# A change to a kernel

A Trainium2 kernel in Tile. Each change is traced through the code before it is run; then its result is given, and at the end why.

## The inputs

From the reference program:

~~~python
D_MODEL = 1024
BATCH = 1
SEQ = 1024
DEPTH = 1
CTX_LEN = 256
GRID_W = 64
GLA_HEADS = 4
GLA_DK = 128
GLA_DV = 256
GLA_KW = GLA_HEADS * GLA_DK
GLA_VW = GLA_HEADS * GLA_DV
GATE_RANK = 16
GATE_NORM = 16.0
CHUNK = 64
ROPE_BASE = 10000.0
POOL_WINDOWS = (2, 4, 8, 16)
POOL_GROUPS = 4
POOL_W = D_MODEL
POOL_GW = POOL_W // POOL_GROUPS
EPS = 1e-6
IN_SPLITS = (GLA_KW, GLA_KW, GLA_VW, GLA_VW, GATE_RANK, GATE_RANK, POOL_W, POOL_W, D_MODEL, D_MODEL)
D_IN = 2 * GLA_KW + 2 * GLA_VW + 2 * GATE_RANK + 2 * POOL_W + 2 * D_MODEL
kernel_name = "hybrid_gla_pool_prefix_dit"
_drawn_inputs = setup_inputs
def setup_inputs(seed: int = 0) -> dict:
    key = jax.random.key(seed)
    ks = jax.random.split(key, 24)
    f32 = jnp.float32
    nrm = lambda k, s, sc: jax.random.normal(k, s, f32) * sc
    return {
        "x": nrm(ks[0], (BATCH, SEQ, D_MODEL), 1.0),
        "c": nrm(ks[1], (BATCH, D_MODEL), 1.0),
        "ctx": nrm(ks[2], (BATCH, CTX_LEN, D_MODEL), 1.0),
        "c_ctx": nrm(ks[3], (D_MODEL,), 1.0),
        "w_mod": nrm(ks[4], (DEPTH, D_MODEL, 3 * D_MODEL), D_MODEL ** -0.5),
        "b_mod": nrm(ks[5], (DEPTH, 3 * D_MODEL), 0.01),
        "norm_g": 1.0 + nrm(ks[6], (DEPTH, D_MODEL), 0.1),
        "w_in": nrm(ks[7], (DEPTH, D_MODEL, D_IN), D_MODEL ** -0.5),
        "w_gate_up_f": nrm(ks[8], (DEPTH, GATE_RANK, GLA_KW), GATE_RANK ** -0.5),
        "b_gate_f": jax.random.uniform(ks[9], (DEPTH, GLA_KW), f32, 1.0, 5.0),
        "w_gate_up_b": nrm(ks[10], (DEPTH, GATE_RANK, GLA_KW), GATE_RANK ** -0.5),
        "b_gate_b": jax.random.uniform(ks[11], (DEPTH, GLA_KW), f32, 1.0, 5.0),
        "gla_norm_g": 1.0 + nrm(ks[12], (DEPTH, GLA_DV), 0.1),
        "w_pool": nrm(ks[13], (DEPTH, POOL_GROUPS, POOL_GW, POOL_GW), POOL_GW ** -0.5),
        "pool_scale": 1.0 + nrm(ks[14], (DEPTH, POOL_W), 0.1),
        "w_branch_a": nrm(ks[15], (DEPTH, GLA_VW, D_MODEL), GLA_VW ** -0.5),
        "w_branch_b": nrm(ks[16], (DEPTH, POOL_W, D_MODEL), POOL_W ** -0.5),
        "w_out": nrm(ks[17], (DEPTH, D_MODEL, D_MODEL), D_MODEL ** -0.5),
        "final_norm_g": 1.0 + nrm(ks[18], (D_MODEL,), 0.1),
    }
def setup_inputs(seed=0):
    import zlib
    import numpy as np
    out = dict(_drawn_inputs(seed))
    spreads = {}
    factors = {'b_mod': 4.914}
    for name, (base, spread) in spreads.items():
        noise = np.random.default_rng([zlib.crc32(name.encode()), seed]).standard_normal(out[name].shape)
        drawn = base * np.exp(spread * noise) if base else spread * noise
        out[name] = __import__('jax').numpy.asarray(drawn.astype(out[name].dtype))
    for name, factor in factors.items():
        out[name] = (out[name] * factor).astype(out[name].dtype)
    return out
~~~

## The kernel

This version passes the check below. Parts that the changes do not touch are left out, as marked.

~~~python
from contextlib import ExitStack
import numpy as np
import concourse.bass as bass
import concourse.tile as tile
from concourse import mybir
from concourse._compat import with_exitstack
F32 = mybir.dt.float32
F32R = mybir.dt.float32r
U8 = mybir.dt.uint8
AF = mybir.ActivationFunctionType
ALU = mybir.AluOpType
P = 128
D = 1024
KT = D // P
L = 1024
LC = 256
NH = 4
HALF = 512
CPH = HALF // P
INV_NORM = 1.0 / 16.0
EPS = 1e-6
LEVELS = (64, 32, 16, 8, 4, 2, 1)
WINDOWS = (2, 4, 8, 16)
PAD = 8
O_Q, O_K, O_V, O_ZA, O_LR, O_UB, O_ZB, O_GA, O_GB = 0, 512, 1024, 2048, 3072, 3104, 4128, 5152, 6176
R_C, R_CC, R_BSH, R_BSC, R_NG, R_PS, R_BF, R_BB, R_GG, N_ROWS = 0, 8, 16, 24, 32, 40, 48, 52, 56, 58
C_ID, C_ONE, C_M, C_CNT, N_CONST = 0, 128, 256, 258, 284
BUFS = dict(h=32, wr=2, wh=4, wl=4, z=2, t8=1, lr=4, s2=8, sw=2, v=8, qk=8, bx=2, A=2, kt=2, S=6, S0=4, on=1,
            tb=4, dec=4, r2=4)
BANKS = dict(pj=3, sc=2, o=1, st=1, tr=1)
@with_exitstack
def hybrid_kernel(ctx: ExitStack, tc: tile.TileContext, x, ctx_in, rows, w_mod, b_gate_row,
                  w_in, w_up_f, w_up_b, w_pool, w_a, w_b, w_out, fin_g, consts, masks, rope, out):
    nc = tc.nc
    sb = ctx.enter_context(tc.tile_pool(name="sb", bufs=1))
    ps = ctx.enter_context(tc.tile_pool(name="ps", bufs=1, space=bass.MemoryType.PSUM))
    dr = ctx.enter_context(tc.tile_pool(name="dr", bufs=1, space=bass.MemoryType.DRAM))
    n_tiles = [0]
    def T(tag, shape, dt=F32):
        n_tiles[0] += 1
        return sb.tile(shape, dt, name=f"{tag}_{n_tiles[0]}", tag=tag, bufs=BUFS[tag])
    def PT(tag):
        n_tiles[0] += 1
        return ps.tile([P, HALF], F32, name=f"p{tag}_{n_tiles[0]}", tag=tag, bufs=BANKS[tag])
    def const(name, shape, dt=F32):
        return sb.tile(shape, dt, name=name)
    def act(out, in_, func=AF.Copy, **kw):
        return nc.scalar.activation(out, in_, func, **kw)
    def tt(out, a, b, op):
        return nc.vector.tensor_tensor(out=out, in0=a, in1=b, op=op)
    def ts(out, a, s1, op0, s2=None, op1=None):
        if op1 is None:
            return nc.vector.tensor_scalar(out=out, in0=a, scalar1=s1, scalar2=None, op0=op0)
        return nc.vector.tensor_scalar(out=out, in0=a, scalar1=s1, scalar2=s2, op0=op0, op1=op1)
    def stt(out, a, s, b, op0, op1):
        return nc.vector.scalar_tensor_tensor(out=out, in0=a, scalar=s, in1=b, op0=op0, op1=op1)
    def mm(out, lhsT, rhs, start, stop):
        return nc.tensor.matmul(out, lhsT=lhsT, rhs=rhs, start=start, stop=stop)
    def load(out, in_):
        return nc.sync.dma_start(out=out, in_=in_)
    def split(hi, lo, src):
        act(hi, src)
        tt(lo, src, hi.bitcast(F32), ALU.subtract)
    def chunks(ap, n=P):
        return ap.rearrange("p (c n) -> p c n", n=n)
    cst = const("cst", [P, N_CONST])
    load(cst, consts)
    ident = cst[:, C_ID:C_ID + P]
    ones = cst[:, C_ONE:C_ONE + P]
    m_lo = cst[:, C_M:C_M + 1]
    m_sgn = cst[:, C_M + 1:C_M + 2]
    rows_sb = T("on", [N_ROWS, P])
    load(rows_sb, rows)
    cols = const("cols", [P, N_ROWS])
    pcol = PT("tr")
    nc.tensor.transpose(pcol[:, :N_ROWS], rows_sb, ident[:N_ROWS, :N_ROWS])
    silc = const("silc", [P, KT, 2])
    act(silc.rearrange("p k s -> p s k"), chunks(pcol[:, R_C:R_C + 16], KT), AF.Silu)
    act(cols, pcol[:, :N_ROWS])
    b1 = const("b1", [P, KT])
    ts(b1, cols[:, R_BSC:R_BSC + KT], 1.0, ALU.add)
    mhalf = const("mhalf", [P, 1])
    nc.vector.memset(mhalf, -0.5)
    msk = const("msk", [P, len(LEVELS), P], U8)
    pow_in = const("pow_in", [P, 10])
    rstd0 = const("rstd0", [P, 10])
    ssq = const("ssq", [P, 10, 2])
    junk = T("A", [P, HALF])
    xs = [None] * 10
    def load_x(t, tags):
        src = ctx_in[t * P:(t + 1) * P] if t < 2 else x[(t - 2) * P:(t - 1) * P]
        xs[t] = [T(tags[dh], [P, HALF]) for dh in range(2)]
        for dh in range(2):
            load(xs[t][dh], src[:, dh * HALF:(dh + 1) * HALF])
    def normalise(t):
        for dh in range(2):
            act(junk, xs[t][dh], AF.Square, accum_out=ssq[:, t, dh:dh + 1])
        tt(pow_in[:, t:t + 1], ssq[:, t, 0:1], ssq[:, t, 1:2], ALU.add)
        ts(pow_in[:, t:t + 1], pow_in[:, t:t + 1], 1.0 / D, ALU.mult, EPS, ALU.add)
        nc.gpsimd.tensor_tensor(out=rstd0[:, t:t + 1], in0=pow_in[:, t:t + 1], in1=mhalf, op=ALU.pow)
        for dh in range(2):
            ts(xs[t][dh], xs[t][dh], rstd0[:, t:t + 1], ALU.mult)
    def load_half(g):
        for t in range(4):
            load_x(2 + g * 4 + t, [("v", "qk")[g]] * 2)
        for t in range(4):
            normalise(2 + g * 4 + t)
    def low_rank_weights():
        wraw = T("wr", [P, KT, 32])
        load(wraw, w_in[:, O_LR:O_LR + 32].rearrange("(k p) n -> p k n", p=P))
        wlh, wll = T("wh", [P, KT, 32], F32R), T("wl", [P, KT, 32], F32R)
        split(wlh, wll, wraw)
        wlr = T("z", [P, KT, 2, 2, 2, 16], F32R)
        for d in range(2):
            for part, srcw in enumerate((wlh, wll)):
                for rep in range(2):
                    act(wlr[:, :, d, part, rep, :], srcw[:, :, d * 16:(d + 1) * 16].bitcast(F32))
        wup = T("wr", [P, HALF])
        for rep in range(4):
            load(wup[rep * 16:(rep + 1) * 16], w_up_f)
            load(wup[64 + rep * 16:64 + (rep + 1) * 16], w_up_b)
        wup_hi, wup_lo = T("lr", [P, HALF], F32R), T("lr", [P, HALF], F32R)
        split(wup_hi, wup_lo, wup)
        return wlr, wup_hi, wup_lo
    sA = const("sA", [P, KT, 2])
    shA = const("shA", [P, KT, 2])
    pmt = PT("o")
    sil4 = const("sil4", [P, KT, 4])
    nc.gpsimd.memset(sil4, 0.0)
    act(sil4[:, :, 0:2], silc)
    cs4 = const("cs4", [P, KT, 4], F32R)
    split(cs4[:, :, 0:2], cs4[:, :, 2:4], silc)
    for b in range(4):
        s_, half_ = b % 2, b // 2
        c0 = s_ * D + half_ * HALF
        pm = PT("st" if b % 2 else "tr")
        if b == 2:
            wlr, wup_hi, wup_lo = low_rank_weights()
            for t in range(2):
                load_x(t, ["S0", "S0"])
            for t in range(2):
                normalise(t)
        for kt in range(KT):
            w = T("h", [P, HALF])
            load(w, w_mod[kt * P:(kt + 1) * P, c0:c0 + HALF])
            if kt % 2 == 0:
                mm(pm[:4], sil4[:, kt, :], w, kt == 0, kt == KT - 1)
                continue
            hi, lo = T("wh", [P, HALF], F32R), T("wl", [P, HALF], F32R)
            split(hi, lo, w)
            mm(pm[:4], cs4[:, kt, :], hi, kt == 0, False)
            mm(pm[:4], cs4[:, kt, :], lo, False, kt == KT - 1)
        mrow = T("on", [4, HALF])
        act(mrow, pm[:4])
        for i in range(4):
            nc.tensor.transpose(pmt[:, b * 16 + i * 4:b * 16 + i * 4 + 4], mrow[:, i * P:(i + 1) * P], ident[:4, :4])
        mv = chunks(pmt[:, b * 16:b * 16 + 16], 4)
        ks = slice(half_ * 4, half_ * 4 + 4)
        col4 = lambda ap: chunks(ap, 1).to_broadcast([P, 4, 2])
        if s_ == 0:
            tt(shA[:, ks, :], mv[:, :, 2:4], col4(cols[:, R_BSH + half_ * 4:R_BSH + half_ * 4 + 4]), ALU.add)
            tt(shA[:, ks, :], shA[:, ks, :], mv[:, :, 0:2], ALU.add)
        else:
            tt(sA[:, ks, :], mv[:, :, 2:4], col4(b1[:, ks]), ALU.add)
            tt(sA[:, ks, :], sA[:, ks, :], mv[:, :, 0:2], ALU.add)
            tt(sA[:, ks, :], sA[:, ks, :], col4(cols[:, R_NG + half_ * 4:R_NG + half_ * 4 + 4]), ALU.mult)
    def modulate(kt, t0, n, c, ptag):
        pt = PT(ptag)
        for i in range(n // P):
            nc.tensor.transpose(pt[:, i * P:(i + 1) * P],
                                xs[t0 + i][kt // 4][:, (kt % 4) * P:(kt % 4 + 1) * P], ident)
        return pt[:, :n], sA[:, kt, c:c + 1], shA[:, kt, c:c + 1]
    hc = [None] * KT
    for kt in range(KT):
        if kt % 2 == 0:
            hc2 = T("s2", [P, 2, LC])
        hc[kt] = hc2[:, kt % 2, :]
        pt, sc_c, sh_c = modulate(kt, 0, LC, 1, "pj" if kt % 2 else "sc")
        act(hc[kt], pt, AF.Identity, scale=sc_c, bias=sh_c)
    hH = [[None] * KT for _ in range(2)]
    hL = [[None] * KT for _ in range(2)]
    def latent_half(g):
        for kt in range(KT):
            hH[g][kt], hL[g][kt] = T("h", [P, HALF], F32R), T("h", [P, HALF], F32R)
            pt, sc_c, sh_c = modulate(kt, 2 + g * 4, HALF, 0, "sc")
            hf = T("kt", [P, HALF])
            if kt % 2:
                act(hf, pt, AF.Identity, scale=sc_c, bias=sh_c)
                act(hH[g][kt], hf)
            else:
                act(hH[g][kt], pt, AF.Identity, scale=sc_c, bias=sh_c)
                ts(hf, pt, sc_c, ALU.mult, sh_c, ALU.add)
            tt(hL[g][kt], hf, hH[g][kt].bitcast(F32), ALU.subtract)
    def wslot(src, shape, col_scale=None):
        _, nk, n = shape
        per = HALF // n
        parts = []
        with tc.high_priority():
            raw = T("wr", shape)
            load(raw, src)
            if col_scale is not None:
                tt(raw, raw, col_scale.rearrange("p (k n) -> p k n", k=1).to_broadcast(shape), ALU.mult)
            for k0 in range(0, nk, per):
                kn = min(per, nk - k0)
                hi, lo = T("wh", [P, kn, n], F32R), T("wl", [P, kn, n], F32R)
                split(hi, lo, raw[:, k0:k0 + kn, :])
                parts += [(hi[:, i, :], lo[:, i, :]) for i in range(kn)]
        return parts
    def wcols(w, c0, n=P):
        return w[:, c0:c0 + n].rearrange("(k p) n -> p k n", p=P)
    def wquad(w, c0, col_scale=None):
        parts = []
        for kh in range(2):
            src = w[kh * HALF:(kh + 1) * HALF, c0:c0 + 256]
            parts += wslot(src.rearrange("(k p) n -> p k n", p=P), [P, 4, 256], col_scale)
        return parts
    def proj_t(w, rhs_hi, rhs_lo, n):
        pt = PT("pj")
        nk = len(w)
        for k in range(nk):
            whi, wlo = w[k]
            mm(pt[:, :n], whi, rhs_hi[k], k == 0, False)
            mm(pt[:, :n], whi, rhs_lo[k], False, False)
            mm(pt[:, :n], wlo, rhs_hi[k], False, k == nk - 1)
        return pt
    def proj_n(w, lhs_hi, lhs_lo, tok):
        pt = PT("pj")
        for k in range(KT):
            whi, wlo = w[k]
            mm(pt[:, :256], lhs_hi[k][:, tok], whi, k == 0, False)
            mm(pt[:, :256], lhs_hi[k][:, tok], wlo, False, False)
            mm(pt[:, :256], lhs_lo[k][:, tok], whi, False, k == KT - 1)
        return pt
    R = [None] * 3
    def low_rank(seg, rh, rl):
        n = LC if seg == 0 else HALF
        pt = PT("pj")
        for k in range(KT):
            wl_k = wlr[:, k].rearrange("p d a r n -> p (d a r n)")
            if seg == 0:
                mm(pt[:, :n], wl_k.bitcast(F32), rh[k], k == 0, k == KT - 1)
            else:
                mm(pt[:, :n], wl_k, rh[k], k == 0, False)
                mm(pt[:, :n], wl_k, rl[k], False, k == KT - 1)
        hi_t, t_t = T("sw", [P, HALF], F32R), T("sw", [P, HALF])
        act(hi_t[:, :n], pt[:, :n])
        act(t_t[:, :n], pt[:, :n], scale=m_lo)
        R[seg] = T("lr", [P, HALF], F32R)
        stt(R[seg][:, :n], hi_t[:, :n].bitcast(F32), m_sgn, t_t[:, :n], ALU.mult, ALU.add)
    def gate_in(pt, h, d, seg, n):
        rr = R[seg][64 * d:64 * d + 64, :n]
        for i, w in enumerate((wup_hi, wup_lo)):
            mm(pt, w[64 * d:64 * d + 64, h * P:(h + 1) * P], rr, i == 0, i == 1)
        return cols[:, R_BF + 4 * d + h:R_BF + 4 * d + h + 1]
    def scan(out, src, init):
        nc.vector.tensor_tensor_scan(out=out, data0=ones[:, :out.shape[-1]], data1=src, initial=init,
                                     op0=ALU.mult, op1=ALU.add)
    S0 = [None] * NH
    def ctx_gates():
        e = T("t8", [P, NH, 2, LC])
        xm = [T("bx", [P, 2, 2, LC]) for _ in range(2)]
        for h in range(NH):
            pt = PT("o")
            for d in range(2):
                pd = pt[:, d * LC:(d + 1) * LC]
                bcol = gate_in(pd, h, d, 0, LC)
                act(e[:, h, d, :], pd, AF.Abs, bias=bcol)
                ts(xm[h // 2][:, h % 2, d, :], pd, bcol, ALU.add, 0.0, ALU.min)
        act(e, e, AF.Exp, scale=-1.0)
        act(e, e, AF.Ln, bias=1.0)
        for h in range(NH):
            ls = xm[h // 2][:, h % 2]
            tt(ls, ls, e[:, h], ALU.subtract)
            for c in range(2):
                c0, c1 = c * P, (c + 1) * P
                scan(e[:, h, 0, c0:c1], ls[:, 0, c0:c1], e[:, h, 0, c0 - 1:c0] if c else 0.0)
            scan(e[:, h, 1, 1:P], ls[:, 1, 0:P - 1], 0.0)
            scan(e[:, h, 1, P:LC], ls[:, 1, P - 1:LC - 1], e[:, h, 1, P - 1:P])
        nc.gpsimd.memset(e[:, :, 1, 0:1], 0.0)
        return e
    def transpose_k(src, tag):
        pt = PT("tr")
        for i in range(CPH):
            nc.tensor.transpose(pt[:, i * P:(i + 1) * P], src[:, i * P:(i + 1) * P], ident)
        kT = T(tag, [P, CPH, P])
        act(kT, chunks(pt))
        return kT
    def ctx_weights(src, shape):
        n_ctx[0] += 1
        w = T("z" if n_ctx[0] % 3 == 2 else "wr", shape)
        load(w, src)
        return w
    n_ctx = [0]
    def ctx_proj(h):
        wk = ctx_weights(wcols(w_in, O_K + h * P), [P, KT, P])
        pc = PT("pj")
        for k in range(KT):
            mm(pc[:, :LC], wk[:, k, :], hc[k], k == 0, k == KT - 1)
        kc = T("s2", [P, LC])
        act(kc, pc[:, :LC])
        vc = T("S", [P, 2, 256])
        pv = chunks(PT("pj"), 256)
        wv = []
        for kh in range(2):
            src = w_in[kh * HALF:(kh + 1) * HALF, O_V + h * 256:O_V + (h + 1) * 256]
            wv.append(ctx_weights(src.rearrange("(k p) n -> p k n", p=P), [P, 4, 256]))
        for t in range(2):
            for k in range(KT):
                mm(pv[:, t, :], hc[k][:, t * P:(t + 1) * P], wv[k // 4][:, k % 4, :], k == 0, k == KT - 1)
        act(vc, pv)
        return kc, vc
    def ctx_state(h, kc, vc):
        bc, xc = e_ctx[:, h, 0, :], e_ctx[:, h, 1, :]
        kk = T("bx", [P, 2, LC])
        tt(kk[:, 0, :], bc[:, LC - 1:LC].to_broadcast([P, LC]), bc, ALU.subtract)
        act(kk[:, 0, :], kk[:, 0, :], AF.Exp, scale=INV_NORM)
        act(kk[:, 1, :], xc, AF.Exp, scale=INV_NORM)
        tt(kk, kk, kc.rearrange("p (d n) -> p d n", d=1).to_broadcast([P, 2, LC]), ALU.mult)
        kT = transpose_k(kk.rearrange("p d n -> p (d n)"), "on")
        pt = PT("st")
        for d in range(2):
            for c in range(2):
                mm(pt[:, d * 256:(d + 1) * 256], kT[:, d * 2 + c, :], vc[:, c, :], c == 0, c == 1)
        S0[h] = T("S0", [P, 2, 256])
        act(S0[h], chunks(pt, 256))
    def rope_apply(pt, hf, scale):
        q = T("qk", [P, HALF])
        act(q, pt, scale=scale)
        sw = T("sw", [P, HALF])
        for a in range(2):
            for b in range(2):
                o = a * 64 + b * 32
                i = a * 64 + (1 - b) * 32
                load(sw[o:o + 32], q[i:i + 32])
        sl = slice(hf * HALF, (hf + 1) * HALF)
        tt(q, q, cosT[:, sl], ALU.mult)
        tt(sw, sw, sinT[:, sl], ALU.mult)
        tt(q, q, sw, ALU.add)
        return q
    def head_proj(h):
        st = {"q": [None, None], "k": [None, None], "v": []}
        wv = wquad(w_in, O_V + h * 256)
        for t in range(8):
            if t % 2 == 0:
                vt = T("v", [P, 2, 256])
            pt = proj_n(wv, hH[t // CPH], hL[t // CPH], slice((t % CPH) * P, (t % CPH + 1) * P))
            act(vt[:, t % 2, :], pt[:, :256])
            st["v"].append(vt[:, t % 2, :])
        wk = wslot(wcols(w_in, O_K + h * P), [P, KT, P])
        for hf in range(2):
            st["k"][hf] = rope_apply(proj_t(wk, hH[hf], hL[hf], HALF), hf, 1.0)
        wq = wslot(wcols(w_in, O_Q + h * P), [P, KT, P])
        for hf in range(2):
            st["q"][hf] = rope_apply(proj_t(wq, hH[hf], hL[hf], HALF), hf, float(P) ** -0.5)
        return st
    def gates(h):
        e, xm, tb = [None, None], [None, None], [None, None]
        for hf in (1, 0):
            e[hf] = T("bx", [P, 2, HALF])
            xm[hf] = [T("s2", [P, HALF]) for _ in range(2)]
            for d in range(2):
                pt = PT("pj")
                bcol = gate_in(pt, h, d, hf + 1, HALF)
                act(e[hf][:, d, :], pt, AF.Abs, bias=bcol)
                ts(xm[hf][d], pt, bcol, ALU.add, 0.0, ALU.min)
        for hf in (1, 0):
            act(e[hf], e[hf], AF.Exp, scale=-1.0)
        for hf in (1, 0):
            act(e[hf], e[hf], AF.Ln, bias=1.0)
        for hf in (1, 0):
            for d in range(2):
                tt(xm[hf][d], xm[hf][d], e[hf][:, d, :], ALU.subtract)
            bt, xt = e[hf][:, 0, :], e[hf][:, 1, :]
            for c in range(CPH):
                c0, c1 = c * P, (c + 1) * P
                scan(xt[:, c0 + 1:c1], xm[hf][1][:, c0:c1 - 1], 0.0)
                scan(bt[:, c0:c1], xm[hf][0][:, c0:c1], 0.0)
            nc.gpsimd.memset(chunks(xt)[:, :, 0:1], 0.0)
            tb[hf] = T("tb", [P, CPH])
            tt(tb[hf], chunks(xt)[:, :, P - 1], chunks(xm[hf][1])[:, :, P - 1], ALU.add)
        return [t[:, 0, :] for t in e], [t[:, 1, :] for t in e], tb
    def scaled_exp(dst, src, k):
        act(dst, src, AF.Exp, scale=INV_NORM)
        tt(dst, dst, k, ALU.mult)
    def level_scores(hl, li, A, q, k, B, X):
        nb = HALF // (2 * hl)
        Bv, Xv = chunks(B, 2 * hl), chunks(X, 2 * hl)
        bm = Bv[:, :, hl - 1:hl].to_broadcast([P, nb, hl])
        xm = Xv[:, :, hl:hl + 1].to_broadcast([P, nb, hl])
        eq = T("s2", [P, HALF])
        eqv = chunks(eq, 2 * hl)
        tt(eqv[:, :, hl:], Bv[:, :, hl:], bm, ALU.subtract)
        tt(eqv[:, :, :hl], xm, Xv[:, :, :hl], ALU.subtract)
        scaled_exp(eq, eq, q)
        ek = k
        if hl > 1:
            ek = T("s2", [P, HALF])
            ekv = chunks(ek, 2 * hl)
            tt(ekv[:, :, :hl], bm, Bv[:, :, :hl], ALU.subtract)
            tt(ekv[:, :, hl:], Xv[:, :, hl:], xm, ALU.subtract)
            scaled_exp(ek, ek, k)
        pl = PT("sc")
        for c in range(CPH):
            cs = slice(c * P, (c + 1) * P)
            mm(pl[:, cs], ek[:, cs], eq[:, cs], True, True)
        nc.vector.copy_predicated(A, msk[:, li:li + 1, :].to_broadcast([P, CPH, P]), chunks(pl))
    def gla(h, st):
        q, k, v = st["q"], st["k"], st["v"]
        B, X, TB = gates(h)
        wz = [wslot(wcols(w_in, O_ZA + h * 256 + m * P), [P, KT, P]) for m in range(2)]
        ga = [T("z", [P, L + 2 * PAD]) for _ in range(2)]
        for m in range(2):
            for hf in range(2):
                act(ga[m][:, hf * HALF:(hf + 1) * HALF], proj_t(wz[m], hH[hf], hL[hf], HALF))
            act(ga[m][:, :L], ga[m][:, :L], AF.Silu)
        ST = [T("S", [P, 2, 256]) for _ in range(6)]
        slots = [t[:, i, :] for t in ST for i in range(2)]
        Sb = slots[:7] + [S0[h][:, 1, :]]
        Sf = [S0[h][:, 0, :]] + slots[7:11] + slots[:3]
        dec = [None, None]
        for hf in (1, 0):
            dec[hf] = T("dec", [P, 2, CPH])
            act(dec[hf][:, 0, :], chunks(B[hf])[:, :, P - 1], AF.Exp, scale=INV_NORM)
            act(dec[hf][:, 1, :], TB[hf], AF.Exp, scale=INV_NORM)
        for hf in (1, 0):
            kb = T("s2", [P, HALF])
            scaled_exp(kb, X[hf], k[hf])
            kT = transpose_k(kb, "kt")
            for c in range(CPH - 1, -1, -1):
# ... lines 430 to 432 left out
                if c % 2 == 1:
                    pt = chunks(PT("st"), 256)
                mm(pt[:, c % 2, :], kT[:, c, :], v[ch], True, True)
                stt(Sb[ch - 1], Sb[ch], dec[hf][:, 1, c:c + 1], pt[:, c % 2, :], ALU.mult, ALU.add)
        for hf in range(2):
            A = T("A", [P, CPH, P])
            pd = PT("sc")
            for c in range(CPH):
                cs = slice(c * P, (c + 1) * P)
                mm(pd[:, cs], k[hf][:, cs], q[hf][:, cs], True, True)
            stt(A, chunks(pd), 2.0, ident.rearrange("p (c n) -> p c n", c=1).to_broadcast([P, CPH, P]),
                ALU.mult, ALU.mult)
            for li, hl in enumerate(LEVELS):
                level_scores(hl, li, A, q[hf], k[hf], B[hf], X[hf])
# ... lines 447 to 455 left out
            for c in range(CPH):
# ... lines 457 to 459 left out
                if c % 2 == 0:
                    pt = chunks(PT("st"), 256)
                mm(pt[:, c % 2, :], kT[:, c, :], v[ch], True, True)
                stt(Sf[ch + 1], Sf[ch], dec[hf][:, 0, c:c + 1], pt[:, c % 2, :], ALU.mult, ALU.add)
            for cp in range(2):
                po = chunks(PT("o"), 256)
                on = T("on", [P, 2, 256])
                r2 = T("r2", [P, 3, 2])
                for j in range(2):
                    c = cp * 2 + j
                    ch = hf * CPH + c
                    cs = slice(c * P, (c + 1) * P)
                    mm(po[:, j, :], A[:, c, :], v[ch], True, False)
                    mm(po[:, j, :], qf[:, cs], Sf[ch], False, False)
                    mm(po[:, j, :], qb[:, cs], Sb[ch], False, True)
                    act(on[:, j, :], po[:, j, :], AF.Square, accum_out=r2[:, 0, j:j + 1])
                ts(r2[:, 1, :], r2[:, 0, :], 1.0 / 256, ALU.mult, EPS, ALU.add)
                nc.gpsimd.tensor_tensor(out=r2[:, 2, :], in0=r2[:, 1, :], in1=mhalf.to_broadcast([P, 2]), op=ALU.pow)
                for j in range(2):
                    act(on[:, j, :], po[:, j, :], scale=r2[:, 2, j:j + 1])
                ptr = PT("tr")
                for m in range(2):
                    for j in range(2):
                        nc.tensor.transpose(ptr[:, m * 256 + j * P:m * 256 + (j + 1) * P],
                                            on[:, j, m * P:(m + 1) * P], ident)
                for m in range(2):
                    ch = hf * CPH + cp * 2
                    gs = ga[m][:, ch * P:(ch + 2) * P]
                    stt(gs, ptr[:, m * 256:(m + 1) * 256], cols[:, R_GG + m:R_GG + m + 1], gs,
                        ALU.mult, ALU.mult)
        for m in range(2):
            load(ga_dram[2 * h + m], ga[m][:, :L])
    low_rank(0, hc, None)
    kv = [ctx_proj(0)]
    load_half(0)
    e_ctx = ctx_gates()
    latent_half(0)
    load_half(1)
    kv.append(ctx_proj(1))
    low_rank(1, hH[0], hL[0])
    latent_half(1)
    ctx_state(0, *kv[0])
    ctx_state(1, *kv[1])
    kv.append(ctx_proj(2))
    low_rank(2, hH[1], hL[1])
    kv.append(ctx_proj(3))
    ctx_state(2, *kv[2])
    ctx_state(3, *kv[3])
    msk_f = T("t8", [P, len(LEVELS), P])
    load(msk_f, masks)
    nc.vector.tensor_copy(msk, msk_f)
    rope_t = T("t8", [P, 2, L])
    load(rope_t, rope)
    cosT, sinT = rope_t[:, 0, :], rope_t[:, 1, :]
    ga_dram = [dr.tile([P, L], F32, name=f"ga{i}") for i in range(2 * NH)]
    st = head_proj(0)
    for h in range(NH):
        gla(h, st)
        if h + 1 < NH:
            st = head_proj(h + 1)
    def pool_gate(g):
        zb = [[None, None], [None, None]]
        for m in range(2):
            wz = wslot(wcols(w_in, O_ZB + g * 256 + m * P), [P, KT, P])
            for hf in range(2):
                zb[m][hf] = T("qk", [P, HALF])
                act(zb[m][hf], proj_t(wz, hH[hf], hL[hf], HALF), AF.Silu)
        return zb
    OPS = ("R11", "T2", "T3", "T1", "R21", "T4", "R22")
    gb_dram = [{n: dr.tile([P, HALF], F32, name=f"gb{g}_{n}") for n in OPS} for g in range(4)]
    cnt0 = [C_CNT + sum(WINDOWS[:g]) - g for g in range(4)]
    def pool_pad():
        u = T("t8", [P, 2, L + 2 * PAD])
        nc.gpsimd.memset(u[:, :, :PAD], 0.0)
        nc.gpsimd.memset(u[:, :, PAD + L:], 0.0)
        return u
    def pool_u(g):
        u = pool_pad()
        for m in range(2):
            wu = wslot(wcols(w_in, O_UB + g * 256 + m * P), [P, KT, P])
            for hf in range(2):
                act(u[:, m, PAD + hf * HALF:PAD + (hf + 1) * HALF], proj_t(wu, hH[hf], hL[hf], HALF))
        return u
    def pool_diff(g, u):
# ... lines 544 to 553 left out
        sv = s[cur][:, PAD:PAD + L]
        for c0, n, t0 in ((cnt0[g], half, 0), (cnt0[g] + half, half - 1, L - half + 1)):
            if n:
                tt(sv[:, t0:t0 + n], sv[:, t0:t0 + n], cst[:, c0:c0 + n], ALU.mult)
        stt(sv, sv, 1.0 / w, u[:, PAD:PAD + L], ALU.mult, ALU.subtract)
        res = []
        for hf in range(2):
# ... lines 561 to 576 left out
    def pool_mix(g, d, zb):
        wp = wslot(w_pool[g].rearrange("(k p) n -> p k n", p=P), [P, 2, 256])
        for m in range(2):
            kt = 2 * g + m
            wpm = [tuple(t[:, m * P:(m + 1) * P] for t in pair) for pair in wp]
            for hf in range(2):
                pt = proj_t(wpm, [d[i][hf][0] for i in range(2)], [d[i][hf][1] for i in range(2)], HALF)
                z_ = zb[m][hf]
                stt(z_, pt, cols[:, R_PS + kt:R_PS + kt + 1], z_, ALU.mult, ALU.mult)
        block_values(g, zb[0][0], zb[0][1], zb[1][1], zb[1][0])
# ... lines 587 to 602 left out
    def half(ap, hf):
        return ap[:, hf * HALF:(hf + 1) * HALF]
    def f(t):
        return t.bitcast(F32)
    def block_operands(o, val):
        def put(n, v):
            if n not in o:
                o[n] = slot2(tags[n])
                split(*o[n], v)
# ... lines 612 to 622 left out
    def operands_h(g, tags, temps):
        k0, k1 = 2 * g, 2 * g + 1
        o = {"R11": (hH[0][k0], hL[0][k0]), "R21": (hH[0][k1], hL[0][k1]), "R22": (hH[1][k1], hL[1][k1])}
        val = [T(t, [P, HALF]) for t in temps]
        for v, (hf, kt) in zip(val, ((0, k0), (1, k0), (1, k1), (0, k1))):
            tt(v, f(hH[hf][kt]), f(hL[hf][kt]), ALU.add)
        return block_operands(o, val + [tags])
    def operands_dram(src, tags):
        o = {}
        for n in OPS:
            raw = T("qk", [P, HALF])
            load(raw, src[n])
            o[n] = slot2(tags[n])
            split(*o[n], raw)
        return o
    n_pieces = [0]
    piece_tag = ["h"]
    def block_weights(w, c0):
        raw = [T("wr", [P, 4, 256]) for _ in range(2)]
        for j in range(2):
            load(raw[j], w[:, c0:c0 + 256].rearrange("(g j p) n -> j p g n", j=2, p=P)[j])
        (l11, l21), (l12, l22) = [(r[:, :, :P], r[:, :, P:]) for r in raw]
        def piece():
            n_pieces[0] += 1
            th, tl = (("wh", "wl"), ("wh", "wl"), (piece_tag[0],) * 2)[n_pieces[0] % 3]
            return T(th, [P, 4, P], F32R), T(tl, [P, 4, P], F32R)
        res = {}
        def put(n, v):
            res[n] = piece()
            split(*res[n], v)
# ... lines 653 to 665 left out
    PRODUCTS = (("L11", "R11"), ("S2", "T2"), ("S3", "T3"), ("S1", "T1"), ("L12", "R21"), ("L22", "T4"), ("S4", "R22"))
    BANK_CYCLE = ("pj", "sc", "pj", "sc", "pj")
    n_banks = [0]
    def block_product(w, c0, ops, outs, post, by_rows=False, pre=None):
        with tc.high_priority():
            wt = block_weights(w, c0)
# ... lines 672 to 674 left out
        def part(pt, i, g):
            (a_hi, a_lo), (x_hi, x_lo) = wt[PRODUCTS[i][0]], ops[g][PRODUCTS[i][1]]
            mm(pt, a_hi[:, g, :], x_hi, g == 0, False)
            mm(pt, a_hi[:, g, :], x_lo, False, False)
            mm(pt, a_lo[:, g, :], x_hi, False, g == 3)
# ... lines 680 to 715 left out
    order = (3, 2, 1, 0)
    def pool_gate_blocks(g, by_rows=False):
        outs = [[T("qk", [P, HALF]) for _ in range(2)] for _ in range(2)]
        block_product(w_in, O_ZB + g * 256, h_ops, outs,
                      lambda m, hf: act(outs[m][hf], outs[m][hf], AF.Silu), by_rows)
        return outs
    def pool_u_blocks(g, by_rows=False):
        u = pool_pad()
        outs = [[u[:, m, PAD + hf * HALF:PAD + (hf + 1) * HALF] for hf in range(2)] for m in range(2)]
        block_product(w_in, O_UB + g * 256, h_ops, outs, lambda m, hf: None, by_rows)
        return u
    def add_h_ops():
        k = len(h_ops)
        h_ops.append(operands_h(k, {n: t[k] for n, t in h_tags.items()},
                                ("A", "A", "sw", "sw") if k < 3 else ("wh", "wh", "wl", "wl")))
    def out_tiles(tag="s2"):
        return [[T(tag, [P, HALF]) for _ in range(2)] for _ in range(2)]
    sg_dram = [[dr.tile([P, L], F32, name=f"sg{i}_{m}") for m in range(KT)] for i in range(2)]
    def gate_pair(i, mp, tag="s2"):
        outs = out_tiles(tag)
        def post(m, hf):
            act(outs[m][hf], outs[m][hf], AF.Sigmoid)
            load(half(sg_dram[i][2 * mp + m], hf), outs[m][hf])
        block_product(w_in, (O_GB, O_GA)[i] + mp * 256, h_ops, outs, post)
# ... lines 740 to 755 left out
    def release_order(tags):
        return [tags[n][g] for n in OPS for g in range(4)]
    def op_tags(lists):
        return {n: [lists[g][i] for g in range(4)] for i, n in enumerate(OPS)}
# ... lines 760 to 762 left out
    mb_dram = [dr.tile([P, L], F32, name=f"mb{m}") for m in range(KT)]
# ... lines 764 to 766 left out
    def gb_operands(g):
        return operands_dram(gb_dram[g], {n: b_tags[n][g] for n in OPS})
# ... lines 769 to 776 left out
    def pool_out(mp):
        outs, sg = out_tiles(), {}
        def pre():
            for m, hf in ((1, 1), (0, 0), (1, 0), (0, 1)):
                sg[m, hf] = T("qk", [P, HALF])
                load(sg[m, hf], half(sg_dram[0][2 * mp + m], hf))
        def post(m, hf):
            tt(outs[m][hf], outs[m][hf], sg[m, hf], ALU.mult)
            load(half(mb_dram[2 * mp + m], hf), outs[m][hf])
        block_product(w_b, mp * 256, gb_ops, outs, post, mp == 0, pre)
# ... lines 787 to 793 left out
    for kt in range(KT):
        for hf in range(2):
# ... lines 796 to 805 left out
        for hf in range(2):
# ... lines 807 to 826 left out
        for hf in range(2):
# ... lines 828 to 832 left out
        for dh in range(2):
# ... lines 834 to 838 left out
    def finish(t):
        ts(yst[:, t, 1:2], yss[:, t, 3:4], 1.0 / D, ALU.mult, yst[:, t, 0:1], ALU.add)
        nc.gpsimd.tensor_tensor(out=yst[:, t, 2:3], in0=yst[:, t, 1:2], in1=mhalf, op=ALU.pow)
        for dh in range(2):
            act(y[t][dh], y[t][dh], scale=yst[:, t, 2:3])
            load(out[t * P:(t + 1) * P, dh * HALF:(dh + 1) * HALF], y[t][dh])
# ... lines 845 to 867 left out
    c0 = C_CNT
# ... lines 869 to 877 left out
        same = (i[:, None] // (2 * h)) == (i[None, :] // (2 * h))
# ... lines 879 to 892 left out
def kernel(**inputs):
    import concourse.bacc as bacc
    from concourse.bass_utils import run_bass_kernel_spmd
    def get(name):
        return np.ascontiguousarray(inputs[name])
# ... lines 898 to 911 left out
    args = [nc.dram_tensor(n, a.shape, mybir.dt.from_np(a.dtype), kind="ExternalInput").ap()
            for n, a in arrays.items()]
    args.append(nc.dram_tensor("out", (L, D), F32, kind="ExternalOutput").ap())
# ... lines 915 to 919 left out
~~~

## The check

Each version is built for the chip and then run in the instruction-level simulator with its race detector on. The run must end, and the outputs must be finite and agree with the reference within bounds. A version can fail by a data race, a semaphore race, a deadlock, NaN or inf, wrong values, a read of memory that it has not written, or a refusal by the build. The simulator fills memory that was never written with NaN and refuses most reads of bytes that still belong to an earlier tile. Tile gives a tile its slot at its first write; tiles of one tag take their slots in the order in which the code first writes them, while other ready work may be reordered; a deadlock over slots is found when the kernel is built.

## Change 1, to the kernel above

~~~diff
--- before.py
+++ after.py
@@ -1,4 +1,4 @@
-from contextlib import ExitStack
+from contextlib import ExitStack, nullcontext
 import numpy as np
 import concourse.bass as bass
 import concourse.tile as tile
@@ -25,7 +25,7 @@
 O_Q, O_K, O_V, O_ZA, O_LR, O_UB, O_ZB, O_GA, O_GB = 0, 512, 1024, 2048, 3072, 3104, 4128, 5152, 6176
 R_C, R_CC, R_BSH, R_BSC, R_NG, R_PS, R_BF, R_BB, R_GG, N_ROWS = 0, 8, 16, 24, 32, 40, 48, 52, 56, 58
 C_ID, C_ONE, C_M, C_CNT, N_CONST = 0, 128, 256, 258, 284
-BUFS = dict(h=32, wr=2, wh=4, wl=4, z=2, t8=1, lr=4, s2=8, sw=2, v=8, qk=8, bx=2, A=2, kt=2, S=6, S0=4, on=1,
+BUFS = dict(h=32, wr=2, wh=4, wl=4, z=2, t8=1, lr=5, s2=8, sw=2, v=8, qk=8, bx=2, A=2, kt=2, S=6, S0=4, on=1,
             tb=4, dec=4, r2=4)
 BANKS = dict(pj=3, sc=2, o=1, st=1, tr=1)
 @with_exitstack
@@ -87,9 +87,11 @@
     ssq = const("ssq", [P, 10, 2])
     junk = T("A", [P, HALF])
     xs = [None] * 10
-    def load_x(t, tags):
+    def load_x(t):
+        tag = "S0" if t < 2 else "v" if t < 6 else "qk"
+        loaded.append(t)
         src = ctx_in[t * P:(t + 1) * P] if t < 2 else x[(t - 2) * P:(t - 1) * P]
-        xs[t] = [T(tags[dh], [P, HALF]) for dh in range(2)]
+        xs[t] = [T(tag, [P, HALF]) for dh in range(2)]
         for dh in range(2):
             load(xs[t][dh], src[:, dh * HALF:(dh + 1) * HALF])
     def normalise(t):
@@ -100,11 +102,6 @@
         nc.gpsimd.tensor_tensor(out=rstd0[:, t:t + 1], in0=pow_in[:, t:t + 1], in1=mhalf, op=ALU.pow)
         for dh in range(2):
             ts(xs[t][dh], xs[t][dh], rstd0[:, t:t + 1], ALU.mult)
-    def load_half(g):
-        for t in range(4):
-            load_x(2 + g * 4 + t, [("v", "qk")[g]] * 2)
-        for t in range(4):
-            normalise(2 + g * 4 + t)
     def low_rank_weights():
         wraw = T("wr", [P, KT, 32])
         load(wraw, w_in[:, O_LR:O_LR + 32].rearrange("(k p) n -> p k n", p=P))
@@ -130,19 +127,49 @@
     act(sil4[:, :, 0:2], silc)
     cs4 = const("cs4", [P, KT, 4], F32R)
     split(cs4[:, :, 0:2], cs4[:, :, 2:4], silc)
+    def modulate(kt, t0, n, c, ptag):
+        pt = PT(ptag)
+        for i in range(n // P):
+            nc.tensor.transpose(pt[:, i * P:(i + 1) * P],
+                                xs[t0 + i][kt // 4][:, (kt % 4) * P:(kt % 4 + 1) * P], ident)
+        return pt[:, :n], sA[:, kt, c:c + 1], shA[:, kt, c:c + 1]
+    hH = [[None] * KT for _ in range(2)]
+    hL = [[None] * KT for _ in range(2)]
+    def split_rows(kt, t0, n, c, hi, lo):
+        pt, sc_c, sh_c = modulate(kt, t0, n, c, ("sc", "pj")[kt % 2])
+        hf = T("s2", [P, n])
+        if kt % 2:
+            act(hf, pt, AF.Identity, scale=sc_c, bias=sh_c)
+            act(hi, hf)
+        else:
+            act(hi, pt, AF.Identity, scale=sc_c, bias=sh_c)
+            ts(hf, pt, sc_c, ALU.mult, sh_c, ALU.add)
+        tt(lo, hf, hi.bitcast(F32), ALU.subtract)
+    def latent_rows(g, kts):
+        for kt in kts:
+            hH[g][kt], hL[g][kt] = T("h", [P, HALF], F32R), T("h", [P, HALF], F32R)
+            split_rows(kt, 2 + g * 4, HALF, 0, hH[g][kt], hL[g][kt])
+    hcH, hcL = [None] * KT, [None] * KT
+    def context_rows():
+        for kt in range(KT):
+            if kt % 2 == 0:
+                hc2, lc2 = T("S", [P, 2, LC], F32R), T("v", [P, 2, LC], F32R)
+            hcH[kt], hcL[kt] = hc2[:, kt % 2, :], lc2[:, kt % 2, :]
+            split_rows(kt, 0, LC, 1, hcH[kt], hcL[kt])
+    token_tiles = [2, 3, 4, 5, 0, 1, 6, 7, 8, 9]
+    loaded = []
     for b in range(4):
         s_, half_ = b % 2, b // 2
         c0 = s_ * D + half_ * HALF
         pm = PT("st" if b % 2 else "tr")
         if b == 2:
             wlr, wup_hi, wup_lo = low_rank_weights()
-            for t in range(2):
-                load_x(t, ["S0", "S0"])
-            for t in range(2):
-                normalise(t)
         for kt in range(KT):
             w = T("h", [P, HALF])
             load(w, w_mod[kt * P:(kt + 1) * P, c0:c0 + HALF])
+            if kt % 2 == 1 and token_tiles and b * KT + kt in (1, 3, 5, 7, 17, 19, 21, 23, 25, 27):
+                load_x(token_tiles.pop(0))
+                normalise(loaded[-1])
             if kt % 2 == 0:
                 mm(pm[:4], sil4[:, kt, :], w, kt == 0, kt == KT - 1)
                 continue
@@ -164,38 +191,18 @@
             tt(sA[:, ks, :], mv[:, :, 2:4], col4(b1[:, ks]), ALU.add)
             tt(sA[:, ks, :], sA[:, ks, :], mv[:, :, 0:2], ALU.add)
             tt(sA[:, ks, :], sA[:, ks, :], col4(cols[:, R_NG + half_ * 4:R_NG + half_ * 4 + 4]), ALU.mult)
-    def modulate(kt, t0, n, c, ptag):
-        pt = PT(ptag)
-        for i in range(n // P):
-            nc.tensor.transpose(pt[:, i * P:(i + 1) * P],
-                                xs[t0 + i][kt // 4][:, (kt % 4) * P:(kt % 4 + 1) * P], ident)
-        return pt[:, :n], sA[:, kt, c:c + 1], shA[:, kt, c:c + 1]
-    hc = [None] * KT
-    for kt in range(KT):
-        if kt % 2 == 0:
-            hc2 = T("s2", [P, 2, LC])
-        hc[kt] = hc2[:, kt % 2, :]
-        pt, sc_c, sh_c = modulate(kt, 0, LC, 1, "pj" if kt % 2 else "sc")
-        act(hc[kt], pt, AF.Identity, scale=sc_c, bias=sh_c)
-    hH = [[None] * KT for _ in range(2)]
-    hL = [[None] * KT for _ in range(2)]
-    def latent_half(g):
-        for kt in range(KT):
-            hH[g][kt], hL[g][kt] = T("h", [P, HALF], F32R), T("h", [P, HALF], F32R)
-            pt, sc_c, sh_c = modulate(kt, 2 + g * 4, HALF, 0, "sc")
-            hf = T("kt", [P, HALF])
-            if kt % 2:
-                act(hf, pt, AF.Identity, scale=sc_c, bias=sh_c)
-                act(hH[g][kt], hf)
-            else:
-                act(hH[g][kt], pt, AF.Identity, scale=sc_c, bias=sh_c)
-                ts(hf, pt, sc_c, ALU.mult, sh_c, ALU.add)
-            tt(hL[g][kt], hf, hH[g][kt].bitcast(F32), ALU.subtract)
+        if b == 1:
+            latent_rows(0, range(4))
+    for t in token_tiles:
+        load_x(t)
+    for t in token_tiles:
+        normalise(t)
+    ahead = [False]
     def wslot(src, shape, col_scale=None):
         _, nk, n = shape
         per = HALF // n
         parts = []
-        with tc.high_priority():
+        with tc.high_priority() if ahead[0] else nullcontext():
             raw = T("wr", shape)
             load(raw, src)
             if col_scale is not None:
@@ -237,11 +244,8 @@
         pt = PT("pj")
         for k in range(KT):
             wl_k = wlr[:, k].rearrange("p d a r n -> p (d a r n)")
-            if seg == 0:
-                mm(pt[:, :n], wl_k.bitcast(F32), rh[k], k == 0, k == KT - 1)
-            else:
-                mm(pt[:, :n], wl_k, rh[k], k == 0, False)
-                mm(pt[:, :n], wl_k, rl[k], False, k == KT - 1)
+            mm(pt[:, :n], wl_k, rh[k], k == 0, False)
+            mm(pt[:, :n], wl_k, rl[k], False, k == KT - 1)
         hi_t, t_t = T("sw", [P, HALF], F32R), T("sw", [P, HALF])
         act(hi_t[:, :n], pt[:, :n])
         act(t_t[:, :n], pt[:, :n], scale=m_lo)
@@ -257,27 +261,30 @@
                                      op0=ALU.mult, op1=ALU.add)
     S0 = [None] * NH
     def ctx_gates():
-        e = T("t8", [P, NH, 2, LC])
+        e = [T("z", [P, 2, 2, LC]) for _ in range(2)]
         xm = [T("bx", [P, 2, 2, LC]) for _ in range(2)]
         for h in range(NH):
             pt = PT("o")
             for d in range(2):
                 pd = pt[:, d * LC:(d + 1) * LC]
                 bcol = gate_in(pd, h, d, 0, LC)
-                act(e[:, h, d, :], pd, AF.Abs, bias=bcol)
+                act(e[h // 2][:, h % 2, d, :], pd, AF.Abs, bias=bcol)
                 ts(xm[h // 2][:, h % 2, d, :], pd, bcol, ALU.add, 0.0, ALU.min)
-        act(e, e, AF.Exp, scale=-1.0)
-        act(e, e, AF.Ln, bias=1.0)
+        for t in e:
+            act(t, t, AF.Exp, scale=-1.0)
+        for t in e:
+            act(t, t, AF.Ln, bias=1.0)
         for h in range(NH):
-            ls = xm[h // 2][:, h % 2]
-            tt(ls, ls, e[:, h], ALU.subtract)
+            ls, eh = xm[h // 2][:, h % 2], e[h // 2][:, h % 2]
+            tt(ls, ls, eh, ALU.subtract)
             for c in range(2):
                 c0, c1 = c * P, (c + 1) * P
-                scan(e[:, h, 0, c0:c1], ls[:, 0, c0:c1], e[:, h, 0, c0 - 1:c0] if c else 0.0)
-            scan(e[:, h, 1, 1:P], ls[:, 1, 0:P - 1], 0.0)
-            scan(e[:, h, 1, P:LC], ls[:, 1, P - 1:LC - 1], e[:, h, 1, P - 1:P])
-        nc.gpsimd.memset(e[:, :, 1, 0:1], 0.0)
-        return e
+                scan(eh[:, 0, c0:c1], ls[:, 0, c0:c1], eh[:, 0, c0 - 1:c0] if c else 0.0)
+            scan(eh[:, 1, 1:P], ls[:, 1, 0:P - 1], 0.0)
+            scan(eh[:, 1, P:LC], ls[:, 1, P - 1:LC - 1], eh[:, 1, P - 1:P])
+        for t in e:
+            nc.gpsimd.memset(t[:, :, 1, 0:1], 0.0)
+        return [e[h // 2][:, h % 2] for h in range(NH)]
     def transpose_k(src, tag):
         pt = PT("tr")
         for i in range(CPH):
@@ -285,33 +292,22 @@
         kT = T(tag, [P, CPH, P])
         act(kT, chunks(pt))
         return kT
-    def ctx_weights(src, shape):
-        n_ctx[0] += 1
-        w = T("z" if n_ctx[0] % 3 == 2 else "wr", shape)
-        load(w, src)
-        return w
-    n_ctx = [0]
-    def ctx_proj(h):
-        wk = ctx_weights(wcols(w_in, O_K + h * P), [P, KT, P])
-        pc = PT("pj")
-        for k in range(KT):
-            mm(pc[:, :LC], wk[:, k, :], hc[k], k == 0, k == KT - 1)
+    def ctx_k(wk):
         kc = T("s2", [P, LC])
-        act(kc, pc[:, :LC])
+        act(kc, proj_t(wk, hcH, hcL, LC)[:, :LC])
+        return kc
+    def ctx_v(wv):
         vc = T("S", [P, 2, 256])
-        pv = chunks(PT("pj"), 256)
-        wv = []
-        for kh in range(2):
-            src = w_in[kh * HALF:(kh + 1) * HALF, O_V + h * 256:O_V + (h + 1) * 256]
-            wv.append(ctx_weights(src.rearrange("(k p) n -> p k n", p=P), [P, 4, 256]))
         for t in range(2):
-            for k in range(KT):
-                mm(pv[:, t, :], hc[k][:, t * P:(t + 1) * P], wv[k // 4][:, k % 4, :], k == 0, k == KT - 1)
-        act(vc, pv)
-        return kc, vc
+            act(vc[:, t, :], proj_n(wv, hcH, hcL, slice(t * P, (t + 1) * P))[:, :256])
+        return vc
+    def weights_k(h):
+        return wslot(wcols(w_in, O_K + h * P), [P, KT, P])
+    def weights_v(h):
+        return wquad(w_in, O_V + h * 256)
     def ctx_state(h, kc, vc):
-        bc, xc = e_ctx[:, h, 0, :], e_ctx[:, h, 1, :]
-        kk = T("bx", [P, 2, LC])
+        bc, xc = e_ctx[h][:, 0, :], e_ctx[h][:, 1, :]
+        kk = T("kt", [P, 2, LC])
         tt(kk[:, 0, :], bc[:, LC - 1:LC].to_broadcast([P, LC]), bc, ALU.subtract)
         act(kk[:, 0, :], kk[:, 0, :], AF.Exp, scale=INV_NORM)
         act(kk[:, 1, :], xc, AF.Exp, scale=INV_NORM)
@@ -337,21 +333,31 @@
         tt(sw, sw, sinT[:, sl], ALU.mult)
         tt(q, q, sw, ALU.add)
         return q
-    def head_proj(h):
-        st = {"q": [None, None], "k": [None, None], "v": []}
-        wv = wquad(w_in, O_V + h * 256)
+    def head_v(h, st):
+        wv = weights_v(h)
         for t in range(8):
             if t % 2 == 0:
                 vt = T("v", [P, 2, 256])
             pt = proj_n(wv, hH[t // CPH], hL[t // CPH], slice((t % CPH) * P, (t % CPH + 1) * P))
             act(vt[:, t % 2, :], pt[:, :256])
             st["v"].append(vt[:, t % 2, :])
-        wk = wslot(wcols(w_in, O_K + h * P), [P, KT, P])
+        return wv
+    def head_k(h, st):
+        wk = weights_k(h)
         for hf in range(2):
             st["k"][hf] = rope_apply(proj_t(wk, hH[hf], hL[hf], HALF), hf, 1.0)
+        return wk
+    def head_q(h, st):
         wq = wslot(wcols(w_in, O_Q + h * P), [P, KT, P])
         for hf in range(2):
             st["q"][hf] = rope_apply(proj_t(wq, hH[hf], hL[hf], HALF), hf, float(P) ** -0.5)
+    def new_head():
+        return {"q": [None, None], "k": [None, None], "v": []}
+    def head_proj(h):
+        st = new_head()
+        head_v(h, st)
+        head_k(h, st)
+        head_q(h, st)
         return st
     def gates(h):
         e, xm, tb = [None, None], [None, None], [None, None]
@@ -404,9 +410,9 @@
             cs = slice(c * P, (c + 1) * P)
             mm(pl[:, cs], ek[:, cs], eq[:, cs], True, True)
         nc.vector.copy_predicated(A, msk[:, li:li + 1, :].to_broadcast([P, CPH, P]), chunks(pl))
-    def gla(h, st):
+    def gla(h, st, decays):
         q, k, v = st["q"], st["k"], st["v"]
-        B, X, TB = gates(h)
+        B, X, TB = decays
         wz = [wslot(wcols(w_in, O_ZA + h * 256 + m * P), [P, KT, P]) for m in range(2)]
         ga = [T("z", [P, L + 2 * PAD]) for _ in range(2)]
         for m in range(2):
@@ -489,34 +495,35 @@
                         ALU.mult, ALU.mult)
         for m in range(2):
             load(ga_dram[2 * h + m], ga[m][:, :L])
-    low_rank(0, hc, None)
-    kv = [ctx_proj(0)]
-    load_half(0)
-    e_ctx = ctx_gates()
-    latent_half(0)
-    load_half(1)
-    kv.append(ctx_proj(1))
-    low_rank(1, hH[0], hL[0])
-    latent_half(1)
-    ctx_state(0, *kv[0])
-    ctx_state(1, *kv[1])
-    kv.append(ctx_proj(2))
-    low_rank(2, hH[1], hL[1])
-    kv.append(ctx_proj(3))
-    ctx_state(2, *kv[2])
-    ctx_state(3, *kv[3])
-    msk_f = T("t8", [P, len(LEVELS), P])
+    msk_f = T("bx", [P, len(LEVELS), P])
     load(msk_f, masks)
     nc.vector.tensor_copy(msk, msk_f)
     rope_t = T("t8", [P, 2, L])
     load(rope_t, rope)
     cosT, sinT = rope_t[:, 0, :], rope_t[:, 1, :]
+    latent_rows(0, range(4, KT))
+    low_rank(1, hH[0], hL[0])
+    context_rows()
+    low_rank(0, hcH, hcL)
+    latent_rows(1, range(0, KT))
+    low_rank(2, hH[1], hL[1])
+    e_ctx = ctx_gates()
+    st = new_head()
+    wk = head_k(0, st)
+    kc = ctx_k(wk)
+    head_q(0, st)
+    decays = gates(0)
+    wv = head_v(0, st)
+    ctx_state(0, kc, ctx_v(wv))
+    ahead[0] = True
+    for h in range(1, NH):
+        ctx_state(h, ctx_k(weights_k(h)), ctx_v(weights_v(h)))
     ga_dram = [dr.tile([P, L], F32, name=f"ga{i}") for i in range(2 * NH)]
-    st = head_proj(0)
     for h in range(NH):
-        gla(h, st)
+        gla(h, st, decays)
         if h + 1 < NH:
             st = head_proj(h + 1)
+            decays = gates(h + 1)
     def pool_gate(g):
         zb = [[None, None], [None, None]]
         for m in range(2):
~~~

### Trace

1. Hunks in order.
- `nullcontext` import. `lr=5` for 4, adding 2 KiB per partition.
- `load_x(t)` chooses its own tag (S0, v, qk). `load_half` is gone.
- `modulate` moves up. `split_rows`, `latent_rows` and `context_rows` are new (tags h, s2, S, v; banks sc, pj).
- Token loads move into the modulation loop, and `latent_rows(0, range(4))` runs after b=1.
- `wslot` takes high priority only when `ahead[0]`.
- `low_rank` uses hi/lo for the context too. `ctx_gates` moves from t8 to two z tiles.
- `ctx_k` and `ctx_v` replace `ctx_proj`; `kk` moves from bx to kt.
- `head_proj` is cut in three, and `gates` moves out of `gla`. `msk_f` moves to bx. The main sequence is reordered.

2. Are all ten token tiles loaded once? `b * KT + kt` hits 1, 3, 5, 7 at b=0 and pops 2, 3, 4, 5. At b=2 it hits 17, 19, 21, 23 and pops 0, 1, 6, 7. At b=3 it hits 25 and 27 and pops 8, 9. The list is then empty, so the trailing loops do nothing. `loaded[-1]` is the tile just loaded, and `loaded = []` runs before the first call.

3. Does `latent_rows(0, range(4))` read unwritten columns of `sA`? b=0 has s_=0, half_=0 and writes `shA[:, 0:4]`; b=1 has s_=1, half_=0 and writes `sA[:, 0:4]`. For kt 0..3 the call reads just those, plus `xs[2..5][0]`, normalised during b=0. Rows 4..7 come after b=3. The bank of `pmt` ("o") is not asked for again before `ctx_gates`, by which time its last reader at b=3 has been written.

4. Tag h, 32 slots: 16 weight tiles in b=0,1, then 8 latent tiles that stay, then 16 weight tiles, each dead after its split or matmul. Then 8 latent tiles for g=0 and 16 for g=1. Permanent: 8+8+16 = 32. Nothing else takes h in the printed early part, and every w tile's reader precedes the last latent tiles. No cycle.

5. Tag v, 8 slots: xs[2..5] fill all 8. Their last readers are the transposes of `latent_rows(0, range(4, KT))`, before `context_rows` asks for 4 as `lc2`. `head_v(0)` takes the other 4, and both sets are live through the context loop: 8 exactly. `head_proj(1)` asks after `gla(0)`, when `hcL` and the old v tiles are dead.
Tag S, 6 slots: 4 for `hc2`, leaving 2. Each `vc` dies in its own `ctx_state`, so at most two overlap. The six `ST` tiles come only in `gla(0)`, after the last `ctx_v`.
Tag S0, 4 slots: xs[0], xs[1] die in `context_rows`; `S0[h]` follow.
Tag qk, 8 slots: xs[6..9] die in `latent_rows(1, ...)`; then k and q take 4. All close.

6. Tag lr: `wup_hi`, `wup_lo`, R[1], R[0], R[2] are all written before `ctx_gates` reads R[0]. That is five live, which would block with four; `lr=5` covers it.
Tag z, 2 slots: `wlr` stays until `low_rank(2, ...)`. `ctx_gates` comes next and takes both. With no other z tile in between, `e_ctx` lives to `ctx_state(3)`, and `ga` asks later in `gla(0)`. A tile of 1024 floats fits the 1040-float slot.

7. Tag bx, 2 slots: `msk_f` (896 floats, in a 1024-float slot) dies at `tensor_copy`. `ctx_gates` takes two as `xm`, dead after the scans. `gates(0)` takes two, live into `gla(0)`. Would a context state then starve? `kk = T("kt", ...)` no longer uses bx, and kt has two slots with no long holder. `gates(h + 1)` asks after `gla(h)` has been written, as it effectively did before. t8 holds only `rope_t` until the pool.

8. Weights: wh and wl, 4 each. `wslot` with n=128 has per=4 and takes 2 of each; `wquad` takes 4. `wk` is used by `head_k` and `ctx_k`, then `wq` takes the other 2, then `wv` needs all 4. All readers of `wk` and `wq` stand before `head_v`, so they can drain. `ctx_v(wv)` stands before `weights_k(1)`. Argument order in the loop is `weights_k`, `ctx_k`, `weights_v`, `ctx_v`; no pair is held across. wr has two slots and each raw dies at its split. s2: one `kc` plus four `xm` from `gates(0)`, of 8.

9. New operands: `hcH[kt]` and `hcL[kt]` are written as F32R by `act` and `tt`, and meet F32R `whi`, `wlo`, `wlr` in the matmuls. `proj_t` reads `rhs_hi[k]` of width 256 into `pt[:, :256]`; `proj_n` slices 128 tokens, t=0,1. Each group has one start at k=0 and one stop at k=7, alone in its bank. The Trainium skill (PSUM page) has the starting matmul clear bits for a whole bank and quadrant; here each bank holds one open group, so none is clobbered. In `split_rows` ScalarE and VectorE both read one bank when kt is even. The collision that page warns of is ordered by Tile for one tensor.

10. Values: the context now uses hi·hi + hi·lo + lo·hi, as the latent rows do. `ctx_gates` keeps its arithmetic per h through `eh`. The memset of column 0 of direction 1 follows the scans for both tiles, and `ctx_state` reads `e_ctx[h][:, 1, :]` after it. `cosT` is defined before `head_k(0)`; `msk` is written before `gla(0)`.

11. Space in bytes, with printed tags. h 65536, wr 8192, wh+wl 16384, z 8320, t8 8320, lr 10240, s2 16384, sw 4096, v 16384, qk 16384, bx 8192, A 4096, kt 4096, S 12288, S0 8192, on 2048: 209152. With small tags padded to 32, tb, dec and r2 add 384. Printed constants add 3040 (cst 1152, cols 256, msk 896, the rest 736). Sum 212576. The skill's SBUF page gives about 208 KiB, 212992 bytes. That leaves a few hundred; `yst` and `yss`, if 8×3 and 8×4 floats as indexed, take 224. It fits on that reading, but their allocations are left out, so the total cannot be closed.

12. `ahead`: `nullcontext()` is a valid context. Turning priority off for head 0 alters only scheduling order. From head 1 on, slots of a tag are still handed out in code order. The later operand tags in `slot2` and `take` are left out; the change touches them only through the extra lr slot.

13. Weighing: no certain fault was found. The riskiest new accesses are `context_rows` putting `lc2` in v beside the head's v tiles, closed by the 4+4 count and by `latent_rows(0, range(4, KT))` standing first, and the five lr tiles, closed by `lr=5`. The residual risk is a space refusal with under half a KiB left. The forecast is a pass.

Verdict before the run: it passes the check (chance of passing: 80 in 100).

### Result

The version passed the check.

## Why change 1 passed

A near version deadlocked:

~~~text
DeadlockException: Deadlock detected!
Tile t8_973_5481 (needed by I-5482, InstMemset from kernel.py::534) is waiting for a slot of tag 't8' of pool 'sb' (bufs=1); all of that tag's slots are held by t8_177_668.
Tile lr_216_835 (needed by I-836, InstTensorScalarPtr from kernel.py::56) is waiting for a slot of tag 'lr' of pool 'sb' (bufs=4); all of that tag's slots are held by lr_139_552, lr_175_663, lr_37_213, lr_38_214.
Tile sw_234_967 (needed by I-968, InstDMACopy from kernel.py::60) is waiting for a slot of tag 'sw' of pool 'sb' (bufs=2); all of that tag's slots are held by sw_214_831, sw_215_832.
[cut]
~~~

From that version to this one (the hunks that bear on the fault; 3 others are left out):

~~~diff
--- before.py
+++ after.py
@@ -26,5 +26,5 @@
 R_C, R_CC, R_BSH, R_BSC, R_NG, R_PS, R_BF, R_BB, R_GG, N_ROWS = 0, 8, 16, 24, 32, 40, 48, 52, 56, 58
 C_ID, C_ONE, C_M, C_CNT, N_CONST = 0, 128, 256, 258, 284
-BUFS = dict(h=32, wr=2, wh=4, wl=4, z=2, t8=1, lr=4, s2=8, sw=2, v=8, qk=8, bx=2, A=2, kt=2, S=6, S0=4, on=1,
+BUFS = dict(h=32, wr=2, wh=4, wl=4, z=2, t8=1, lr=5, s2=8, sw=2, v=8, qk=8, bx=2, A=2, kt=2, S=6, S0=4, on=1,
             tb=4, dec=4, r2=4)
 BANKS = dict(pj=3, sc=2, o=1, st=1, tr=1)
@@ -490,8 +496,4 @@
         for m in range(2):
             load(ga_dram[2 * h + m], ga[m][:, :L])
-    latent_half(0)
-    low_rank(1, hH[0], hL[0])
-    latent_half(1)
-    low_rank(2, hH[1], hL[1])
     msk_f = T("bx", [P, len(LEVELS), P])
     load(msk_f, masks)
@@ -500,10 +502,14 @@
     load(rope_t, rope)
     cosT, sinT = rope_t[:, 0, :], rope_t[:, 1, :]
+    latent_rows(0, range(4, KT))
+    low_rank(1, hH[0], hL[0])
+    context_rows()
+    low_rank(0, hcH, hcL)
+    latent_rows(1, range(0, KT))
+    low_rank(2, hH[1], hL[1])
+    e_ctx = ctx_gates()
     st = new_head()
     wk = head_k(0, st)
-    context_rows()
-    low_rank(0, hcH, hcL)
     kc = ctx_k(wk)
-    e_ctx = ctx_gates()
     head_q(0, st)
     decays = gates(0)
~~~

The `lr` tag was the easiest place to break. `wup_hi`, `wup_lo`, `R[1]` and `R[2]` are read by `gate_in` for every head, up to the last `gates` call, so four slots stay held. `R[0]` makes five until `ctx_gates` has read it.

The near version had `lr=4` and ran `low_rank(1, ...)` and `low_rank(2, ...)` before `low_rank(0, hcH, hcL)`. The message fits: `lr_216_835` waits with all four slots held, and the write that needs it is at line 56, the body of `stt`, which among the `lr` tiles makes only `R[seg]`; numbered just after `sw_214_831` and `sw_215_832`, as in `low_rank`, it is `R[0]`. The holders are released only after the later heads' `gates`. Each of those calls takes `bx` slots that the head before frees only in its `gla`, and `gla` needs `S0` from `ctx_state`, which needs `e_ctx` and so `R[0]`. The `sw` wait follows: `sw_214_831` and `sw_215_832` are likely that call's `hi_t` and `t_t`. The `t8` wait is likely the pool's padding behind `rope_t`, also downstream.

Here `lr=5` covers all five, and `low_rank(0, hcH, hcL)` now stands before `low_rank(2, hH[1], hL[1])`, so `R[0]` is at most the fourth tile. Either change might suffice alone; neither was run singly. The original kernel managed with four because `ctx_gates()` stood before `low_rank(1, ...)`, freeing the slot of `R[0]`.

The rule, slots by first write and in code order within a tag, comes from the stated check; the message shows only that tiles wait for a slot at an instruction that writes them.

On a chip. No chip run of this version is shown, and a pass in the simulator leaves that open.

The trace in hindsight. Step 6 decided it: five `lr` tiles, covered by `lr=5`. Its remark that five "would block with four" is unproved for this order: `R[2]` would wait for `R[0]`, and `ctx_gates` frees that without needing `R[2]` (not run). The near message shows blocking only for the order with `R[0]` last.

The tag counts recount correctly, and so does the space sum: 212576 bytes, a few hundred under about 208 KiB. The pass settles the space doubt of step 11, which rested on the left-out `yst` and `yss`. It also settles step 12's doubt over the left-out `slot2` and `take`, as far as the build goes.

To carry over. When producers of one tag are reordered, count the tiles whose last readers lie far ahead, and check that a short-lived tile whose reader unblocks those later readers still gets a slot.
